# A change to a kernel

A Trainium2 kernel in Tile for eight cores. Each change is traced through the code before it is run; then its result is given, and at the end why.

## The inputs

From the reference program:

~~~python
D_MODEL = 1024
BATCH = 1
SEQ = 2048
DEPTH = 1
GLA_HEADS = 4
GLA_DK = 64
GLA_DV = 128
GLA_QK_WIDTH = GLA_HEADS * GLA_DK
GLA_WIDTH = GLA_HEADS * GLA_DV
GATE_RANK = 16
GATE_NORMALIZER = 16.0
CHUNK = 64
CONV_WIDTH = D_MODEL // 2
CONV_GROUPS = 8
CONV_K = 3
MIX_WIDTH = GLA_WIDTH + CONV_WIDTH
D_FF = int(math.ceil(8 * D_MODEL / 3 / 256) * 256)
NORM_EPS = 1e-6
COL_Q = GLA_QK_WIDTH
COL_K = GLA_QK_WIDTH
COL_V = GLA_WIDTH
COL_G = GLA_WIDTH
COL_A = GATE_RANK
COL_CB = CONV_WIDTH
COL_CC = CONV_WIDTH
COL_CH = CONV_WIDTH
IN_COLS = COL_Q + COL_K + COL_V + COL_G + COL_A + COL_CB + COL_CC + COL_CH
kernel_name = "hymba_gla_shortconv_block"
_drawn_inputs = setup_float32
def setup_float32(seed: int = 0) -> dict:
    key = jax.random.key(0)
    ks = jax.random.split(key, 16)
    f32 = jnp.float32
    n = lambda k, shape, scale: (jax.random.normal(k, shape, f32) * scale)
    return {
        "x": n(ks[0], (BATCH, SEQ, D_MODEL), 1.0),
        "norm1_g": 1.0 + n(ks[1], (DEPTH, D_MODEL), 0.02),
        "w_in": n(ks[2], (DEPTH, D_MODEL, IN_COLS), D_MODEL ** -0.5),
        "w_gate_up": n(ks[3], (DEPTH, GATE_RANK, GLA_QK_WIDTH), GATE_RANK ** -0.5),
        "b_gate": n(ks[4], (DEPTH, GLA_QK_WIDTH), 0.01),
        "gla_norm_g": 1.0 + n(ks[5], (DEPTH, GLA_DV), 0.02),
        "conv_w": n(ks[6], (DEPTH, CONV_K, CONV_WIDTH), CONV_K ** -0.5),
        "w_out": n(ks[7], (DEPTH, MIX_WIDTH, D_MODEL), MIX_WIDTH ** -0.5),
        "norm2_g": 1.0 + n(ks[8], (DEPTH, D_MODEL), 0.02),
        "w_ffn_gate": n(ks[9], (DEPTH, D_MODEL, D_FF), D_MODEL ** -0.5),
        "w_ffn_up": n(ks[10], (DEPTH, D_MODEL, D_FF), D_MODEL ** -0.5),
        "w_ffn_down": n(ks[11], (DEPTH, D_FF, D_MODEL), D_FF ** -0.5),
        "norm_f_g": 1.0 + n(ks[12], (D_MODEL,), 0.02),
    }
def setup_float32(seed=0):
    import zlib
    import numpy as np
    out = dict(_drawn_inputs(seed))
    spreads = {}
    factors = {'b_gate': 8.0, 'gla_norm_g': 6.834, 'norm2_g': 4.98, 'norm_f_g': 2.887}
    for name, (base, spread) in spreads.items():
        noise = np.random.default_rng([zlib.crc32(name.encode()), seed]).standard_normal(out[name].shape)
        drawn = base * np.exp(spread * noise) if base else spread * noise
        out[name] = __import__('jax').numpy.asarray(drawn.astype(out[name].dtype))
    for name, factor in factors.items():
        out[name] = (out[name] * factor).astype(out[name].dtype)
    return out
def setup_inputs():
    return {k: jnp.asarray(v).astype(jnp.bfloat16) for k, v in setup_float32(0).items()}
~~~

## The kernel

This version passes the check below.

~~~python
import numpy as np
import concourse.bass as bass
from concourse import mybir
from concourse.libnrt import PhysicalAddress
from concourse.replica_groups import get_dma_mask_from_physical, logical_to_physical_core_id
BF = mybir.dt.bfloat16
F32 = mybir.dt.float32
ACT = mybir.ActivationFunctionType
ALU = mybir.AluOpType
ENG = mybir.EngineType
D = 1024
FF = 2816
NB = FF // 128
EPS = 1e-6
CQ, CK, CV, CG, CA, CB, CC, CH = 0, 256, 512, 1024, 1536, 1552, 2064, 2576
GROUPS = [list(range(8))]
def input_shard_spec():
    return {}
def kernel(tc, ins, outs):
    with tc.sbuf_pool(name="P", bufs=1) as P, tc.sbuf_pool(name="F", bufs=1) as F, tc.sbuf_pool(
        name="W", bufs=1
    ) as W, tc.psum_pool(name="acc", bufs=4) as PA, tc.psum_pool(name="tp", bufs=2) as PT, tc.psum_pool(
        name="oo", bufs=1
    ) as PO, tc.manual_schedule(engines={ENG.PE, ENG.DVE, ENG.Activation, ENG.Pool, ENG.SP}):
        build(tc, ins, outs, P, F, W, PA, PT, PO)
def build(tc, ins, outs, P, F, W, PA, PT, PO):
    nc = tc.nc
    V, S, G, PE = nc.vector, nc.scalar, nc.gpsimd, nc.tensor
    out = outs[0]
    x = ins["x"]
    w_in, w_out = ins["w_in"][0], ins["w_out"][0]
    w_g, w_u, w_d = ins["w_ffn_gate"][0], ins["w_ffn_up"][0], ins["w_ffn_down"][0]
    SYNC = mybir.DependencyInfo(mybir.DependencyClass.Sync, mybir.DependencyReason.DATA)
    tab = np.zeros((8, 128, 17), np.float32)
    for r in range(8):
        tab[r, :, 0:8] = (np.arange(8) < r).astype(np.float32)
        tab[r, :, 8:16] = np.where(np.arange(8) < r, 0.0, -1e30)
        tab[r, :, 16] = float(r > 0)
    table = nc.inline_tensor(tab, name="rank_table")
    pid = nc.sync.partition_id()
    xs = [P.tile([128, D], BF, name=f"x{t}") for t in range(2)]
    xh = F.tile([2, D], BF, name="xh", offset=6144)
    hH = F.tile([2, D], BF, name="hH", offset=8192)
    for t in range(2):
        nc.sync.dma_start(out=xs[t][:], in_=x[0, bass.ds(pid * 256 + t * 128, 128), :])
    hoff = (pid * 256 + 2046) % 2048
    nc.sync.dma_start(out=xh[:], in_=x[0, bass.ds(hoff, 2), :])
    rk = P.tile([128, 17], F32, name="rk")
    nc.sync.dma_start(out=rk[:], in_=table[bass.ds(pid, 1), :, :].rearrange("o p c -> (o p) c"))
    off = 0
    def wt(shape, name, dt=BF, at=None):
        nonlocal off
        n = int(np.prod(shape[1:])) * mybir.dt.size(dt)
        o = off if at is None else at
        t = W.tile(shape, dt, name=name, offset=o)
        if at is None:
            off += (n + 63) // 64 * 64
        return t
    held_behind = []
    def load(t, in_):
        d = nc.sync.dma_start(out=t, in_=in_)
        for b in held_behind:
            tc.add_manual_dep(d.ins, b.ins.name, SYNC, reason="exchange_first")
    wi = w_in.rearrange("(o p) c -> p o c", p=128)
    win = {}
    for name, c0, n in [
        ("A", CA, 16), ("K", CK, 256), ("V", CV, 512), ("Q", CQ, 256),
        ("CH", CH, 512), ("CC", CC, 512), ("CB", CB, 512), ("G", CG, 512),
    ]:
        win[name] = (wt([128, 8, n], f"w{name}"), wi[:, :, c0 : c0 + n])
    for name in ("A", "K", "V", "Q", "CH", "CC"):
        load(win[name][0][:], win[name][1])
    wA, wK, wV, wQ, wCH, wCC, wCB, wG = (win[n][0] for n in ("A", "K", "V", "Q", "CH", "CC", "CB", "G"))
    rows1 = P.tile([8, 128], BF, name="rows1")
    rows = P.tile([23, 128], BF, name="rows")
    wup = P.tile([16, 256], BF, name="wup")
    gf = P.tile([128, D], BF, name="gf")
    ident = P.tile([128, 128], BF, name="ident")
    cmf = P.tile([128, 128], F32, name="cmf", tag="oj")
    causal = P.tile([128, 128], mybir.dt.uint16, name="causal")
    warm = P.tile([128, 128], BF, name="warm")
    one = P.tile([128, 1], F32, name="one")
    rst = P.tile([128, 2, 8], F32, name="rst")
    qz = P.tile([128, 2, 2, 256], BF, name="qz")
    pT = [P.tile([128, 4, 128], BF, name=f"pT{c}") for c in range(2)]
    V.memset(warm[:], 0.0)
    V.memset(ident[:], 0.0)
    V.memset(cmf[:], 1.0)
    V.memset(one[:], 1.0)
    mhalf = P.tile([128, 4], F32, name="mhalf")
    V.memset(mhalf[:], -0.5)
    V.memset(rst[:], 1.0)
    V.memset(rst[:, 1, 0:1], 0.0)
    V.memset(qz[:], 0.0)
    for c in range(2):
        V.memset(pT[c][:], 0.0)
    G.dma_start(out=rows1[:], in_=ins["norm1_g"][0].rearrange("(o p) -> o p", p=128))
    G.affine_select(
        out=ident[:], in_=ident[:], pattern=[[-1, 128]], compare_op=ALU.not_equal, fill=1.0, base=0, channel_multiplier=1
    )
    G.dma_start(out=rows[8:10, :], in_=ins["b_gate"][0].rearrange("(o p) -> o p", p=128))
    G.dma_start(out=wup[:], in_=ins["w_gate_up"][0])
    G.dma_start(out=rows[0:8, :], in_=ins["norm2_g"][0].rearrange("(o p) -> o p", p=128))
    G.dma_start(out=rows[10:22, :], in_=ins["conv_w"][0].rearrange("j (o p) -> (j o) p", p=128))
    G.dma_start(out=rows[22:23, :], in_=ins["gla_norm_g"][:, :])
    tiny = P.tile([128, 3], F32, name="tiny")
    S.activation(tiny[:, 0:1], warm[:, 0:1], ACT.Softplus)
    wp = PA.tile([128, 128], F32, name="acc")
    for _ in range(46):
        PE.matmul(wp[:], warm[:], warm[:], start=True, stop=True)
    njunk = [0]
    def junk_():
        njunk[0] += 1
        return P.tile([128, D], BF, name=f"junk{njunk[0]}", tag="junk")
    def rstd(r, ss, extra=EPS, ps0=0):
        n, w = ss.shape[0], ss.shape[-1]
        if extra:
            G.tensor_scalar(r, ss, extra, None, ALU.add)
            ss = r
        G.tensor_tensor(r, ss, mhalf[ps0 : ps0 + n, 0:w], ALU.pow)
    def sq_acc(src, acc, n, ps=128, ds_=slice(0, D)):
        S.activation(junk_()[0:ps, ds_], src, ACT.Square, scale=float(n) ** -0.5, accum_out=acc)
    hps = []
    def evac(dst, c0, pa, pb, g):
        cols = slice(c0, c0 + 128)
        V.tensor_tensor(dst[:, 0:5, cols], pa[:], g[:, 0:5].unsqueeze(2).to_broadcast([128, 5, 128]), ALU.mult)
        for o in range(5, 8):
            S.activation(dst[:, o, cols], pb[:, o - 5, :], ACT.Copy, scale=g[:, o : o + 1])
    def evac8(dst, src, g, c0, n, lo, nd, hi):
        if nd > lo:
            V.tensor_tensor(
                dst[:, lo:nd, c0 : c0 + n],
                src[:, lo:nd, 0:n],
                g[:, lo:nd].unsqueeze(2).to_broadcast([128, nd - lo, n]),
                ALU.mult,
            )
        for o in range(nd, hi):
            S.activation(dst[:, o, c0 : c0 + n], src[:, o, 0:n], ACT.Copy, scale=g[:, o : o + 1])
    hT = P.tile([128, 8, 258], BF, name="hT", tag="hT")
    ssn = P.tile([128, 5], F32, name="ssn")
    rsn = P.tile([128, 3], F32, name="rsn")
    h = [P.tile([128, D], BF, name=f"h_{t}", tag=f"h{t}") for t in range(2)]
    g1p = PT.tile([128, 8], BF, name="tp")
    PE.transpose(g1p[:], rows1[:], ident[0:8, 0:8])
    g1 = P.tile([128, 8], F32, name="g1")
    V.tensor_copy(g1[:], g1p[:])
    HF = D // 2
    for t in range(2):
        sq_acc(xs[t][:, 0:HF], ssn[:, 2 * t : 2 * t + 1], D, 128, slice(0, HF))
        V.tensor_tensor_reduce(
            h[t][:, HF:D], xs[t][:, HF:D], xs[t][:, HF:D], 1.0 / D, 0.0, ALU.mult, ALU.add, ssn[:, 2 * t + 1 : 2 * t + 2]
        )
        G.tensor_scalar(rsn[:, t : t + 1], ssn[:, 2 * t : 2 * t + 1], ssn[:, 2 * t + 1 : 2 * t + 2], EPS, ALU.add, ALU.add)
        rstd(rsn[:, t : t + 1], rsn[:, t : t + 1], 0.0)
    for t in range(2):
        hpa = PT.tile([128, 5, 128], BF, name="tp")
        hpb = PA.tile([128, 3, 128], BF, name="acc")
        V.tensor_scalar(h[t][:, HF:D], xs[t][:, HF:D], rsn[:, t : t + 1], None, ALU.mult)
        V.tensor_scalar(h[t][:, 0:HF], xs[t][:, 0:HF], rsn[:, t : t + 1], None, ALU.mult)
        for o in (5, 6, 7, 4, 0, 1, 2, 3):
            PE.transpose(hpb[:, o - 5, :] if o >= 5 else hpa[:, o, :], h[t][:, o * 128 : (o + 1) * 128], ident[:])
        hps.append((hpa, hpb))
    for t in range(2):
        evac(hT, 2 + t * 128, *hps[t], g1)
    sq_acc(xh[:], ssn[0:2, 4:5], D, 2)
    rstd(rsn[0:2, 2:3], ssn[0:2, 4:5])
    G.affine_select(
        out=cmf[:], in_=cmf[:], pattern=[[1, 128]], compare_op=ALU.is_ge, fill=0.0, base=0, channel_multiplier=-1
    )
    G.dma_start(out=gf[:], in_=ins["norm_f_g"][:].partition_broadcast(128))
    def mm_T(dst, w, c0, m, lo=2, hi=258):
        for o in range(8):
            PE.matmul(dst, w[:, o, c0 : c0 + m], hT[:, o, lo:hi], start=(o == 0), stop=(o == 7))
    def mm_tok(dst, w, t):
        for o in range(8):
            PE.matmul(dst, hT[:, o, 2 + t * 128 : 130 + t * 128], w[:, o, :], start=(o == 0), stop=(o == 7))
    ap_ = PA.tile([16, 256], F32, name="acc")
    kp = PA.tile([128, 2, 256], F32, name="acc")
    def half(dst, w, c0, m, t):
        cols = slice(t * 128, (t + 1) * 128)
        mm_T(dst[:, cols], w, c0, m, 2 + t * 128, 130 + t * 128)
    half(ap_[:], wA, 0, 16, 0)
    half(kp[:, 0, :], wK, 0, 128, 0)
    half(ap_[:], wA, 0, 16, 1)
    aT = P.tile([16, 256], BF, name="aT")
    V.tensor_copy(aT[:], ap_[:])
    half(kp[:, 0, :], wK, 0, 128, 1)
    svp = PT.tile([128, 23], BF, name="tp")
    PE.transpose(svp[:], rows[:], ident[0:23, 0:23])
    sv = P.tile([128, 23], F32, name="sv")
    V.tensor_copy(sv[:], svp[:])
    g2, gg = sv[:, 0:8], sv[:, 22:23]
    nbg = P.tile([128, 2], F32, name="nbg")
    V.tensor_scalar(nbg[:], sv[:, 8:10], -1.0, None, ALU.mult)
    V.tensor_scalar(hH[:], xh[:], rsn[0:2, 2:3], rk[0:2, 16:17], ALU.mult, ALU.mult)
    V.tensor_copy(causal[:], cmf[:])
    zp = PA.tile([128, 2, 256], F32, name="acc")
    for p in range(2):
        PE.matmul(zp[:, p, :], wup[:, p * 128 : (p + 1) * 128], aT[:], start=True, stop=True)
    mm_T(kp[:, 1, :], wK, 128, 128)
    hph = PT.tile([128, 8, 2], BF, name="tp")
    for o in range(8):
        PE.transpose(hph[:, o, :], hH[:, o * 128 : (o + 1) * 128], ident[0:2, 0:2])
    L = F.tile([128, 2, 256], F32, name="L", offset=0)
    B = F.tile([128, 2, 256], F32, name="B", offset=2048)
    Bc = F.tile([128, 2, 256], F32, name="Bc", offset=4096)
    E1 = F.tile([128, 2, 256], F32, name="E1", offset=6144)
    E2 = F.tile([128, 2, 256], F32, name="E2", offset=8192)
    for p in range(2):
        S.activation(L[:, p, :], zp[:, p, :], ACT.Softplus, bias=nbg[:, p : p + 1], scale=-1.0)
    S.activation(tiny[:, 1:2], L[:, 1, 0:1], ACT.Exp, scale=-1.0)
    snd = P.tile([128, 260], BF, name="snd")
    for p in range(2):
        V.tensor_tensor_scan(
            B[:, p, :], one[:].to_broadcast([128, 256]), L[:, p, :], 0.0, ALU.mult, ALU.add
        )
        for c in range(2):
            s = slice(c * 128, (c + 1) * 128)
            V.tensor_scalar(Bc[:, p, s], B[:, p, s], B[:, p, c * 128 + 63 : c * 128 + 64], None, ALU.subtract)
    v = P.tile([128, 2, 512], BF, name="v")
    def value(t):
        vp = PA.tile([128, 512], F32, name="acc")
        mm_tok(vp[:], wV, t)
        S.copy(v[:, t, :], vp[:])
    value(0)
    S.activation(E2[:], Bc[:], ACT.Exp, scale=1.0 / 16)
    value(1)
    kT = P.tile([128, 2, 256], BF, name="kT")
    V.tensor_tensor(kT[:], kp[:], E2[:], ALU.mult)
    evac8(hT, hph, g1, 0, 2, 0, 8, 8)
    df = P.tile([128, 4, 2], F32, name="df")
    ex = P.tile([128, 4, 2], F32, name="ex")
    et = P.tile([128, 2, 2], F32, name="et")
    V.tensor_copy(df[:, 0, :], Bc[:, :, 127])
    V.tensor_copy(df[:, 1, :], Bc[:, :, 255])
    V.tensor_copy(df[:, 2, :], B[:, :, 63])
    V.tensor_tensor(df[:, 3, :], B[:, :, 191], B[:, :, 127], ALU.subtract)
    V.tensor_copy(snd[:, 256:258], B[:, :, 255])
    V.tensor_tensor(snd[:, 258:260], B[:, :, 255], snd[:, 256:258], ALU.subtract)
    S.activation(ex[:], df[:], ACT.Exp, scale=-1.0 / 16)
    V.tensor_tensor(et[:, 0, :], ex[:, 0, :], ex[:, 2, :], ALU.mult)
    V.tensor_tensor(et[:, 1, :], ex[:, 1, :], ex[:, 3, :], ALU.mult)
    ktp = PT.tile([128, 2, 2, 128], BF, name="tp")
    ktok = P.tile([128, 2, 2, 128], BF, name="ktok")
    for c in range(2):
        for p in range(2):
            PE.transpose(ktp[:, c, p, :], kT[:, p, c * 128 : (c + 1) * 128], ident[:])
    S.copy(ktok[:], ktp[:])
    S.activation(E1[:], Bc[:], ACT.Exp, scale=-1.0 / 16)
    qp = PA.tile([128, 2, 256], F32, name="acc")
    mm_T(qp[:, 0, :], wQ, 0, 128)
    chs, us = [], []
    def conv_h(ct):
        hp_ = PA.tile([128, 258], F32, name="acc")
        mm_T(hp_[:], wCH, ct * 128, 128, 0, 258)
        t = P.tile([128, 258], BF, name=f"chs{ct}")
        S.copy(t[:], hp_[:])
        chs.append(t)
    KV = P.tile([128, 2, 2, 128], F32, name="KV")
    for c in range(2):
        tp_ = PA.tile([128, 2, 256], F32, name="acc")
        for p in range(2):
            PE.matmul(tp_[:, p, :], ktok[:, c, p, :], v[:, c, p * 256 : (p + 1) * 256], start=True, stop=True)
        for p in range(2):
            for hh in range(2):
                s = slice(hh * 64, hh * 64 + 64)
                src = tp_[s, p, hh * 128 : hh * 128 + 128]
                if c == 0:
                    S.activation(KV[s, c, p, :], src, ACT.Copy, scale=ex[s, c, p : p + 1])
                else:
                    V.tensor_scalar(KV[s, c, p, :], src, ex[s, c, p : p + 1], None, ALU.mult)
    mm_T(qp[:, 1, :], wQ, 128, 128)
    conv_h(0)
    for p in range(2):
        V.scalar_tensor_tensor(
            snd[:, p * 128 : (p + 1) * 128], KV[:, 0, p, :], et[:, 1, p : p + 1], KV[:, 1, p, :], ALU.mult, ALU.add
        )
    rcv = P.tile([128, 8, 260], BF, name="rcv")
    with tc.collective(replica_groups=GROUPS, shared_outs=[rcv[:]], sems=1) as cc:
        (rs,) = cc.sems
        inc = cc.remote_dma_broadcast_einops(rcv[:], snd[:], remote_sem=rs, repeat="R p f -> S p R f")
        cc.wait_inc(rs, inc, acquire=[rcv[:]])
        held_behind.append(cc.last_trigger)
    load(wCB[:], win["CB"][1])
    load(wG[:], win["G"][1])
    wO = wt([128, 8, D], "wO")
    wo_v = w_out.rearrange("(o p) c -> p o c", p=128)
    for hf in range(2):
        load(wO[:, 4 * hf : 4 * hf + 4, :], wo_v[:, 4 * hf : 4 * hf + 4, :])
    FC = [(0, 512), (512, 512), (1024, 512), (1536, 512), (2048, 512), (2560, 256)]
    wg_v = w_g.rearrange("(o p) c -> p o c", p=128)
    wu_v = w_u.rearrange("(o p) c -> p o c", p=128)
    g_start = off
    wGs, wUs = [], []
    def load_gu(i, at=None):
        c0, n = FC[i]
        a = wt([128, 8, n], f"wg{i}", at=at)
        load(a[:], wg_v[:, :, c0 : c0 + n])
        b = wt([128, 8, n], f"wu{i}", at=None if at is None else at + n * 16)
        load(b[:], wu_v[:, :, c0 : c0 + n])
        wGs.append(a)
        wUs.append(b)
    for i in range(4):
        load_gu(i)
    held_behind.clear()
    mT = P.tile([128, 8, 256], BF, name="mT")
    ys = {}
    def conv_c(ct):
        cp_ = PA.tile([128, 258], F32, name="acc")
        mm_T(cp_[:], wCC, ct * 128, 128, 0, 258)
        u = P.tile([128, 258], BF, name=f"u{ct}")
        V.tensor_tensor(u[:], cp_[:], chs[ct][:], ALU.mult)
        us.append(u)
    def cw(j, ct):
        return sv[:, 10 + j * 4 + ct : 11 + j * 4 + ct]
    def tap0(ct):
        ys[ct] = P.tile([128, 256], F32, name=f"yy{ct}", tag=f"yy{ct % 3}")
        S.activation(ys[ct][:], us[ct][:, 0:256], ACT.Copy, scale=cw(0, ct))
    yb = {}
    def tap1(ct):
        V.scalar_tensor_tensor(ys[ct][:], us[ct][:, 1:257], cw(1, ct), ys[ct][:], ALU.mult, ALU.add)
    def tap2(ct):
        yb[ct] = P.tile([128, 256], BF, name=f"y{ct}")
        V.scalar_tensor_tensor(yb[ct][:], us[ct][:, 2:258], cw(2, ct), ys[ct][:], ALU.mult, ALU.add)
    def conv_b(ct):
        bp_ = PA.tile([128, 256], F32, name="acc")
        mm_T(bp_[:], wCB, ct * 128, 128)
        V.tensor_tensor(mT[:, 4 + ct, :], bp_[:], yb[ct][:], ALU.mult)
    for p in range(2):
        for hh in range(2):
            s = slice(hh * 64, hh * 64 + 64)
            V.scalar_tensor_tensor(qz[s, p, hh, :], qp[s, p, :], 0.125, E1[s, p, :], ALU.mult, ALU.mult)
    conv_h(1)
    conv_h(2)
    tb = P.tile([128, 2, 8], F32, name="tb")
    cs = P.tile([128, 2, 8], F32, name="cs")
    wj = P.tile([128, 2, 8], F32, name="wj")
    ST = P.tile([128, 2, 128], F32, name="ST")
    Sc = P.tile([128, 2, 2, 128], BF, name="Sc")
    S1 = P.tile([128, 2, 128], F32, name="S1")
    wS = F.tile([128, 7, 128], F32, name="wS", offset=0)
    def prefix():
        V.tensor_tensor(
            tb[:],
            rcv[:, :, 256:258].rearrange("p j c -> p c j"),
            rcv[:, :, 258:260].rearrange("p j c -> p c j"),
            ALU.add,
        )
        V.tensor_tensor(tb[:], tb[:], rk[:, 0:8].unsqueeze(1).to_broadcast([128, 2, 8]), ALU.mult)
        V.tensor_tensor_scan(
            cs[:].rearrange("p a b -> p (a b)"),
            rst[:].rearrange("p a b -> p (a b)"),
            tb[:].rearrange("p a b -> p (a b)"),
            0.0,
            ALU.mult,
            ALU.add,
        )
        for p in range(2):
            V.scalar_tensor_tensor(tb[:, p, :], cs[:, p, :], cs[:, p, 7:8], rk[:, 8:16], ALU.subtract, ALU.add)
        S.activation(wj[:], tb[:], ACT.Exp, scale=1.0 / 16)
        S.activation(tiny[:, 2:3], wj[:, 0, 0:1], ACT.Silu)
        G.tensor_tensor(wS[:], rcv[:, 0:7, 128:256], wj[:, 1, 0:7].unsqueeze(2).to_broadcast([128, 7, 128]), ALU.mult)
        G.tensor_tensor(wS[:, 0:3, :], wS[:, 0:3, :], wS[:, 3:6, :], ALU.add)
        G.tensor_tensor(wS[:, 0, :], wS[:, 0, :], wS[:, 1, :], ALU.add)
        G.tensor_tensor(wS[:, 2, :], wS[:, 2, :], wS[:, 6, :], ALU.add)
        G.tensor_tensor(ST[:, 1, :], wS[:, 0, :], wS[:, 2, :], ALU.add)
    def cpred(c, sp):
        V.copy_predicated(
            pT[c][:], causal[:].unsqueeze(1).to_broadcast([128, 4, 128]), sp[:].rearrange("p a b c -> p (a b) c")
        )
    sps = []
    op = [PO.tile([128, 512], F32, name=f"o{c}") for c in range(2)]
    for c in range(2):
        s = slice(c * 128, (c + 1) * 128)
        sp = PA.tile([128, 2, 2, 128], F32, name="acc")
        for p in range(2):
            PE.matmul(sp[:, p, :, :], kT[:, p, s], qz[:, p, :, s], start=True, stop=True)
        sps.append(sp)
    conv_h(3)
    prefix()
    for c in range(2):
        cpred(c, sps[c])
    conv_c(0)
    tap0(0)
    for c in range(2):
        for hd in range(4):
            PE.matmul(
                op[c][:, hd * 128 : (hd + 1) * 128],
                pT[c][:, hd, :],
                v[:, c, hd * 128 : (hd + 1) * 128],
                start=(hd == 0),
                stop=False,
                skip_group_check=True,
            )
    def st0(j):
        if j == 0:
            V.tensor_scalar(ST[:, 0, :], rcv[:, 0, 0:128], wj[:, 0, 0:1], None, ALU.mult)
        else:
            V.scalar_tensor_tensor(
                ST[:, 0, :], rcv[:, j, 0:128], wj[:, 0, j : j + 1], ST[:, 0, :], ALU.mult, ALU.add
            )
    def sc(p, i):
        if i == 0:
            V.scalar_tensor_tensor(S1[:, p, :], ST[:, p, :], et[:, 0, p : p + 1], KV[:, 0, p, :], ALU.mult, ALU.add)
        elif i == 1:
            V.tensor_scalar(Sc[:, 0, p, :], ST[:, p, :], ex[:, 2, p : p + 1], None, ALU.mult)
        else:
            V.tensor_scalar(Sc[:, 1, p, :], S1[:, p, :], ex[:, 3, p : p + 1], None, ALU.mult)
    conv_c(1)
    tap0(1)
    st0(0)
    st0(1)
    tap1(0)
    st0(2)
    tap2(0)
    st0(3)
    conv_c(2)
    tap0(2)
    st0(4)
    tap1(1)
    st0(5)
    tap2(1)
    st0(6)
    conv_c(3)
    tap0(3)
    for i in range(3):
        for p in range(2):
            sc(p, i)
    ss4 = P.tile([128, 2, 4], F32, name="ss4")
    r4 = P.tile([128, 2, 4], F32, name="r4")
    def inter(t):
        s = slice(t * 128, (t + 1) * 128)
        for hd in range(4):
            PE.matmul(
                op[t][:, hd * 128 : (hd + 1) * 128],
                qz[:, hd // 2, hd % 2, s],
                Sc[:, t, hd // 2, :],
                start=False,
                stop=(hd == 3),
                skip_group_check=True,
            )
        oj = P.tile([128, 128], F32, name=f"oj{t}", tag="oj")
        for hd in range(4):
            S.activation(
                oj[:],
                op[t][:, hd * 128 : (hd + 1) * 128],
                ACT.Square,
                scale=128.0**-0.5,
                accum_out=ss4[:, t, hd : hd + 1],
            )
        rstd(r4[:, t, :], ss4[:, t, :])
    sg = P.tile([128, 2, 512], BF, name="sg")
    def gate(t):
        gp = PA.tile([128, 512], F32, name="acc")
        mm_tok(gp[:], wG, t)
        S.activation(sg[:, t, :], gp[:], ACT.Silu)
    def onorm(t):
        on = P.tile([128, 512], BF, name=f"on{t}")
        for hd in range(4):
            hs = slice(hd * 128, (hd + 1) * 128)
            V.scalar_tensor_tensor(on[:, hs], op[t][:, hs], r4[:, t, hd : hd + 1], sg[:, t, hs], ALU.mult, ALU.mult)
        return on
    def o_to_T(t, on):
        otp = PT.tile([128, 4, 128], BF, name="tp")
        for hd in range(4):
            PE.transpose(otp[:, hd, :], on[:, hd * 128 : (hd + 1) * 128], ident[:])
        V.tensor_scalar(mT[:, 0:4, t * 128 : (t + 1) * 128], otp[:], gg, None, ALU.mult)
    conv_b(0)
    tap1(2)
    tap2(2)
    conv_b(1)
    inter(0)
    tap1(3)
    tap2(3)
    inter(1)
    gate(0)
    conv_b(2)
    on0 = onorm(0)
    gate(1)
    o_to_T(0, on0)
    on1 = onorm(1)
    conv_b(3)
    x1 = [P.tile([128, D], F32, name=f"x1_{t}") for t in range(2)]
    h2T = P.tile([128, 8, 256], BF, name="h2T", tag="hT")
    ss2 = P.tile([128, 2, 4], F32, name="ss2")
    rs2 = P.tile([128, 2], F32, name="rs2")
    h2 = {}
    def proj(t, n, mid=None):
        s = slice(t * 128, (t + 1) * 128)
        mp = PA.tile([128, 512], F32, name="acc")
        for o in range(8):
            PE.matmul(mp[:], mT[:, o, s], wO[:, o, n * 512 : (n + 1) * 512], start=(o == 0), stop=(o == 7))
            if o == 2 and mid:
                mid()
        for q, (lo, hi) in enumerate([(0, 512)] if n == 0 else [(0, 256), (256, 512)]):
            ds_ = slice(n * 512 + lo, n * 512 + hi)
            V.tensor_tensor(x1[t][:, ds_], mp[:, lo:hi], xs[t][:, ds_], ALU.add)
            sq_acc(x1[t][:, ds_], ss2[:, t, n + q : n + q + 1], D, 128, ds_)
        if n == 0:
            V.tensor_scalar(ss2[:, t, 3:4], ss2[:, t, 0:1], EPS, None, ALU.add)
    def norm2_a(t):
        V.tensor_tensor(ss2[:, t, 3:4], ss2[:, t, 3:4], ss2[:, t, 1:2], ALU.add)
        G.tensor_tensor(ss2[:, t, 3:4], ss2[:, t, 3:4], ss2[:, t, 2:3], ALU.add)
        rstd(rs2[:, t : t + 1], ss2[:, t, 3:4], 0.0)
        hh = P.tile([128, D], BF, name=f"h2_{t}", tag=f"h{t}")
        V.tensor_scalar(hh[:, 0:640], x1[t][:, 0:640], rs2[:, t : t + 1], None, ALU.mult)
        S.activation(hh[:, 640:1024], x1[t][:, 640:1024], ACT.Copy, scale=rs2[:, t : t + 1])
        h2[t] = hh
    def norm2_b(t):
        pa = PT.tile([128, 5, 128], BF, name="tp")
        pb = PT.tile([128, 3, 128], BF, name="tp")
        for o in range(8):
            PE.transpose(pa[:, o, :] if o < 5 else pb[:, o - 5, :], h2[t][:, o * 128 : (o + 1) * 128], ident[:])
        evac(h2T, t * 128, pa, pb, g2)
    fT = F.tile([128, NB, 256], BF, name="fT", offset=0)
    nu = [0]
    def unit(f, t0, n):
        ci, c0 = f // 4, (f % 4) * 128
        gu = PA.tile([128, 2, n], F32, name="acc")
        for k, w in enumerate((wGs[ci], wUs[ci])):
            for o in range(8):
                PE.matmul(
                    gu[:, k, :], w[:, o, c0 : c0 + 128], h2T[:, o, t0 : t0 + n], start=(o == 0), stop=(o == 7)
                )
        sgt = P.tile([128, n], BF, name=f"sgt{nu[0]}", tag=f"sgt{nu[0] % 3}")
        nu[0] += 1
        S.activation(sgt[:], gu[:, 0, :], ACT.Silu)
        V.tensor_tensor(fT[:, f, t0 : t0 + n], gu[:, 1, :], sgt[:], ALU.mult)
    proj(0, 0)
    o_to_T(1, on1)
    proj(0, 1)
    norm2_a(0)
    proj(1, 0)
    proj(1, 1, mid=lambda: norm2_b(0))
    NS = 6
    unit(0, 0, 128)
    norm2_a(1)
    unit(1, 0, 128)
    unit(2, 0, 128)
    unit(3, 0, 128)
    norm2_b(1)
    unit(4, 0, 128)
    unit(5, 0, 128)
    load_gu(4, 0)
    load_gu(5, 16384)
    wd_v = w_d.rearrange("(o p) c -> p o c", p=128)
    wDs = []
    def load_d(a, b, at):
        t = wt([128, b - a, D], f"wD{a}", at=at)
        load(t[:], wd_v[:, a:b, :])
        wDs.extend((t, i) for i in range(b - a))
    load_d(0, 6, 24576)
    load_d(6, 12, 36864)
    for f in range(NS):
        unit(f, 128, 128)
    for f in range(NS, NB):
        unit(f, 0, 256)
    load_d(12, 20, g_start)
    load_d(20, 22, g_start + 16384)
    ev = [wt([128, 8, D], f"every{t}", at=g_start + 32768 + t * 16384) for t in range(2)]
    ov = out[0].rearrange("(r t p) d -> t p r d", r=8, t=2)
    with tc.collective(
        replica_groups=GROUPS, shared_outs=[ev[0][:], ev[1][:]], sems=6, alternate_barrier_sems=True
    ) as cc:
        def deliver(k, t, ps, fo):
            for arm in tc.SwitchCoreId([ENG.Pool, ENG.SP]):
                r = arm.logical % 8
                me = arm.pa.phys
                if r:
                    dst = logical_to_physical_core_id(arm.logical - r, arm.node_id_4)
                    to = PhysicalAddress.from_phys(dst, node_id=arm.node_id_4)
                    cc.remote_dma(
                        ev[t][ps, r, :],
                        fo[ps, :],
                        remote_sem=cc.sems[2 * k + r // 4],
                        pid=to.pnc,
                        routing_id=to.rid,
                        dma_engine_mask=get_dma_mask_from_physical(me, dst),
                    )
                else:
                    cc.wait_entry_barrier(synchronizes=[ev[t][ps]])
                    nc.sync.dma_start(out=ov[t][ps, 0, :], in_=fo[ps, :])
                    for g, rs in enumerate((range(1, 4), range(4, 8))):
                        total = 0
                        for q in rs:
                            peer = logical_to_physical_core_id(arm.logical + q, arm.node_id_4)
                            total += get_dma_mask_from_physical(peer, me).bit_count()
                        sl = slice(rs[0], rs[-1] + 1)
                        cc.wait_inc(cc.sems[2 * k + g], total, acquire=[ev[t][ps, sl, :]])
                        nc.sync.dma_start(out=ov[t][ps, sl, :], in_=ev[t][ps, sl, :])
        yT = P.tile([128, 8, 128], BF, name="yT")
        xg = wt([128, 896], "xg", F32, at=0)
        fo1 = P.tile([128, D], BF, name="fo_1", tag="h1")
        parts = [(0, 2), (2, 4), (4, 6), (6, 7), (7, 8)]
        LAST = len(parts) - 1
        st = {}
        def down_mm(b, i):
            if i == 0:
                st[b] = dict(
                    ss=P.tile([128, 6], F32, name=f"ssl{b}"),
                    rf=P.tile([128, 1], F32, name=f"rfl{b}"),
                )
            lo, hi = parts[i]
            acc = PA.tile([128, hi - lo, 64], F32, name="acc")
            for o in range(lo, hi):
                for f in range(NB):
                    PE.matmul(
                        acc[:, o - lo, :],
                        wDs[f][0][:, wDs[f][1], o * 128 : (o + 1) * 128],
                        fT[:, f, 128 + 64 * b : 192 + 64 * b],
                        start=(f == 0),
                        stop=(f == NB - 1),
                    )
            if i == LAST:
                V.tensor_copy(yT[:, lo:hi, 64 * b : 64 * b + 64], acc[:])
            else:
                S.copy(yT[:, lo:hi, 64 * b : 64 * b + 64], acc[:])
        def down_tok(b, i):
            lo, hi = parts[i]
            ps = slice(64 * b, 64 * b + 64)
            tpb, ss = PT.tile([128, hi - lo, 128], BF, name="tp"), st[b]["ss"]
            top = 64 * b + 64
            for o in range(lo, hi):
                PE.transpose(tpb[0:top, o - lo, :], yT[:, o, 0:top], ident[:])
            ds_ = slice(lo * 128, hi * 128)
            xv = x1[1][ps, ds_]
            x3 = xv.rearrange("p (o d) -> p o d", d=128)
            V.tensor_tensor(x3, tpb[ps], x3, ALU.add)
            S.activation(junk_()[ps, ds_], xv, ACT.Square, scale=1.0 / 32, accum_out=ss[ps, i : i + 1])
            if i < LAST:
                G.tensor_tensor(xg[ps, ds_], xv, gf[ps, ds_], ALU.mult)
            if i == 0:
                G.tensor_scalar(ss[ps, 5:6], ss[ps, 0:1], EPS, None, ALU.add)
            else:
                G.tensor_tensor(ss[ps, 5:6], ss[ps, 5:6], ss[ps, i : i + 1], ALU.add)
            if i == LAST:
                rf = st[b]["rf"]
                rstd(rf[ps, :], ss[ps, 5:6], 0.0, 64 * b)
                V.tensor_scalar(fo1[ps, 0:512], xg[ps, 0:512], rf[ps, :], None, ALU.mult)
                S.activation(fo1[ps, 512:896], xg[ps, 512:896], ACT.Copy, scale=rf[ps, :])
                V.scalar_tensor_tensor(
                    fo1[ps, 896:1024], x1[1][ps, 896:1024], rf[ps, :], gf[ps, 896:1024], ALU.mult, ALU.mult
                )
        ssf = P.tile([128, 3], F32, name="ssf")
        fo = P.tile([128, D], BF, name="fo_0", tag="h0")
        for n in range(2):
            ns = slice(n * 512, (n + 1) * 512)
            dp = PA.tile([128, 512], F32, name="acc")
            for f in range(NB):
                PE.matmul(
                    dp[:], fT[:, f, 0:128], wDs[f][0][:, wDs[f][1], ns], start=(f == 0), stop=(f == NB - 1)
                )
            V.tensor_tensor(x1[0][:, ns], dp[:], x1[0][:, ns], ALU.add)
            sq_acc(x1[0][:, ns], ssf[:, n : n + 1], D, 128, ns)
        V.tensor_scalar(ssf[:, 2:3], ssf[:, 0:1], ssf[:, 1:2], EPS, ALU.add, ALU.add)
        rstd(ssf[:, 0:1], ssf[:, 2:3], 0.0)
        for n in range(2):
            ns = slice(n * 512, (n + 1) * 512)
            V.scalar_tensor_tensor(fo[:, ns], x1[0][:, ns], ssf[:, 0:1], gf[:, ns], ALU.mult, ALU.mult)
        down_mm(0, 0)
        deliver(0, 0, slice(0, 128), fo)
        steps = [(b, i) for b in range(2) for i in range(LAST + 1)]
        for prev, cur in zip(steps, steps[1:]):
            down_mm(*cur)
            down_tok(*prev)
            if prev == (0, LAST):
                deliver(1, 1, slice(0, 64), fo1)
        down_tok(1, LAST)
        deliver(2, 1, slice(64, 128), fo1)
~~~

## The check

Each version is built for the chip and then run in the instruction-level simulator with its race detector on. The run must end, and the outputs must be finite and agree with the reference within bounds. A version can fail by a data race, a semaphore race, a deadlock, NaN or inf, wrong values, a read of memory that it has not written, or a refusal by the build. The simulator fills memory that was never written with NaN and refuses most reads of bytes that still belong to an earlier tile. Tile gives a tile its slot at its first write; tiles of one tag take their slots in the order in which the code first writes them, while other ready work may be reordered; a deadlock over slots is found when the kernel is built.

## Change 1, to the kernel above

~~~diff
--- before.py
+++ after.py
@@ -37,16 +37,9 @@
         tab[r, :, 8:16] = np.where(np.arange(8) < r, 0.0, -1e30)
         tab[r, :, 16] = float(r > 0)
     table = nc.inline_tensor(tab, name="rank_table")
-    pid = nc.sync.partition_id()
     xs = [P.tile([128, D], BF, name=f"x{t}") for t in range(2)]
     xh = F.tile([2, D], BF, name="xh", offset=6144)
-    hH = F.tile([2, D], BF, name="hH", offset=8192)
-    for t in range(2):
-        nc.sync.dma_start(out=xs[t][:], in_=x[0, bass.ds(pid * 256 + t * 128, 128), :])
-    hoff = (pid * 256 + 2046) % 2048
-    nc.sync.dma_start(out=xh[:], in_=x[0, bass.ds(hoff, 2), :])
     rk = P.tile([128, 17], F32, name="rk")
-    nc.sync.dma_start(out=rk[:], in_=table[bass.ds(pid, 1), :, :].rearrange("o p c -> (o p) c"))
     off = 0
     def wt(shape, name, dt=BF, at=None):
         nonlocal off
@@ -57,8 +50,8 @@
             off += (n + 63) // 64 * 64
         return t
     held_behind = []
-    def load(t, in_):
-        d = nc.sync.dma_start(out=t, in_=in_)
+    def load(t, in_, eng=nc.sync):
+        d = eng.dma_start(out=t, in_=in_)
         for b in held_behind:
             tc.add_manual_dep(d.ins, b.ins.name, SYNC, reason="exchange_first")
     wi = w_in.rearrange("(o p) c -> p o c", p=128)
@@ -68,7 +61,21 @@
         ("CH", CH, 512), ("CC", CC, 512), ("CB", CB, 512), ("G", CG, 512),
     ]:
         win[name] = (wt([128, 8, n], f"w{name}"), wi[:, :, c0 : c0 + n])
-    for name in ("A", "K", "V", "Q", "CH", "CC"):
+    def load_half(name, hf, eng=nc.sync):
+        o = slice(4 * hf, 4 * hf + 4)
+        load(win[name][0][:, o, :], win[name][1][:, o, :], eng)
+    load(win["A"][0][:], win["A"][1], S)
+    load_half("K", 0, S)
+    pid = nc.sync.partition_id()
+    for t in range(2):
+        nc.sync.dma_start(out=xs[t][:], in_=x[0, bass.ds(pid * 256 + t * 128, 128), :])
+    load_half("K", 1)
+    hoff = (pid * 256 + 2046) % 2048
+    nc.sync.dma_start(out=xh[:], in_=x[0, bass.ds(hoff, 2), :])
+    nc.sync.dma_start(out=rk[:], in_=table[bass.ds(pid, 1), :, :].rearrange("o p c -> (o p) c"))
+    for hf in range(2):
+        load_half("V", hf)
+    for name in ("Q", "CH", "CC"):
         load(win[name][0][:], win[name][1])
     wA, wK, wV, wQ, wCH, wCC, wCB, wG = (win[n][0] for n in ("A", "K", "V", "Q", "CH", "CC", "CB", "G"))
     rows1 = P.tile([8, 128], BF, name="rows1")
@@ -106,7 +113,7 @@
     tiny = P.tile([128, 3], F32, name="tiny")
     S.activation(tiny[:, 0:1], warm[:, 0:1], ACT.Softplus)
     wp = PA.tile([128, 128], F32, name="acc")
-    for _ in range(46):
+    for _ in range(33):
         PE.matmul(wp[:], warm[:], warm[:], start=True, stop=True)
     njunk = [0]
     def junk_():
@@ -138,32 +145,33 @@
             S.activation(dst[:, o, c0 : c0 + n], src[:, o, 0:n], ACT.Copy, scale=g[:, o : o + 1])
     hT = P.tile([128, 8, 258], BF, name="hT", tag="hT")
     ssn = P.tile([128, 5], F32, name="ssn")
-    rsn = P.tile([128, 3], F32, name="rsn")
-    h = [P.tile([128, D], BF, name=f"h_{t}", tag=f"h{t}") for t in range(2)]
+    msn = P.tile([128, 3], F32, name="msn")
+    rsn = P.tile([128, 2], F32, name="rsn")
+    rso = P.tile([128, 2], F32, name="rso")
+    r2 = P.tile([128, 3], F32, name="r2")
+    r2b = P.tile([128, 3, 2], BF, name="r2b")
     g1p = PT.tile([128, 8], BF, name="tp")
     PE.transpose(g1p[:], rows1[:], ident[0:8, 0:8])
     g1 = P.tile([128, 8], F32, name="g1")
     V.tensor_copy(g1[:], g1p[:])
     HF = D // 2
-    for t in range(2):
+    def ssq(t):
         sq_acc(xs[t][:, 0:HF], ssn[:, 2 * t : 2 * t + 1], D, 128, slice(0, HF))
         V.tensor_tensor_reduce(
-            h[t][:, HF:D], xs[t][:, HF:D], xs[t][:, HF:D], 1.0 / D, 0.0, ALU.mult, ALU.add, ssn[:, 2 * t + 1 : 2 * t + 2]
+            junk_()[:, HF:D], xs[t][:, HF:D], xs[t][:, HF:D], 1.0 / D, 0.0, ALU.mult, ALU.add, ssn[:, 2 * t + 1 : 2 * t + 2]
         )
-        G.tensor_scalar(rsn[:, t : t + 1], ssn[:, 2 * t : 2 * t + 1], ssn[:, 2 * t + 1 : 2 * t + 2], EPS, ALU.add, ALU.add)
-        rstd(rsn[:, t : t + 1], rsn[:, t : t + 1], 0.0)
+        G.tensor_scalar(msn[:, t : t + 1], ssn[:, 2 * t : 2 * t + 1], ssn[:, 2 * t + 1 : 2 * t + 2], EPS, ALU.add, ALU.add)
+        rstd(rsn[:, t : t + 1], msn[:, t : t + 1], 0.0)
     for t in range(2):
         hpa = PT.tile([128, 5, 128], BF, name="tp")
         hpb = PA.tile([128, 3, 128], BF, name="acc")
-        V.tensor_scalar(h[t][:, HF:D], xs[t][:, HF:D], rsn[:, t : t + 1], None, ALU.mult)
-        V.tensor_scalar(h[t][:, 0:HF], xs[t][:, 0:HF], rsn[:, t : t + 1], None, ALU.mult)
         for o in (5, 6, 7, 4, 0, 1, 2, 3):
-            PE.transpose(hpb[:, o - 5, :] if o >= 5 else hpa[:, o, :], h[t][:, o * 128 : (o + 1) * 128], ident[:])
+            PE.transpose(hpb[:, o - 5, :] if o >= 5 else hpa[:, o, :], xs[t][:, o * 128 : (o + 1) * 128], ident[:])
         hps.append((hpa, hpb))
+    ssq(0)
     for t in range(2):
         evac(hT, 2 + t * 128, *hps[t], g1)
-    sq_acc(xh[:], ssn[0:2, 4:5], D, 2)
-    rstd(rsn[0:2, 2:3], ssn[0:2, 4:5])
+    ssq(1)
     G.affine_select(
         out=cmf[:], in_=cmf[:], pattern=[[1, 128]], compare_op=ALU.is_ge, fill=0.0, base=0, channel_multiplier=-1
     )
@@ -174,17 +182,23 @@
     def mm_tok(dst, w, t):
         for o in range(8):
             PE.matmul(dst, hT[:, o, 2 + t * 128 : 130 + t * 128], w[:, o, :], start=(o == 0), stop=(o == 7))
-    ap_ = PA.tile([16, 256], F32, name="acc")
     kp = PA.tile([128, 2, 256], F32, name="acc")
+    ap_ = PA.tile([128, 2, 16], F32, name="acc")
+    atok = P.tile([128, 2, 16], BF, name="atok")
     def half(dst, w, c0, m, t):
         cols = slice(t * 128, (t + 1) * 128)
         mm_T(dst[:, cols], w, c0, m, 2 + t * 128, 130 + t * 128)
-    half(ap_[:], wA, 0, 16, 0)
-    half(kp[:, 0, :], wK, 0, 128, 0)
-    half(ap_[:], wA, 0, 16, 1)
+    for t in range(2):
+        half(kp[:, 0, :], wK, 0, 128, t)
+        half(kp[:, 1, :], wK, 128, 128, t)
+        mm_tok(ap_[:, t, :], wA, t)
+        V.tensor_scalar(atok[:, t, :], ap_[:, t, :], rsn[:, t : t + 1], None, ALU.mult)
+    V.reciprocal(r2[:, 0:2], msn[:, 0:2])
+    atp = PT.tile([16, 2, 128], BF, name="tp")
+    for t in range(2):
+        PE.transpose(atp[:, t, :], atok[:, t, :], ident[:])
     aT = P.tile([16, 256], BF, name="aT")
-    V.tensor_copy(aT[:], ap_[:])
-    half(kp[:, 0, :], wK, 0, 128, 1)
+    V.tensor_copy(aT[:].rearrange("p (t n) -> p t n", t=2), atp[:])
     svp = PT.tile([128, 23], BF, name="tp")
     PE.transpose(svp[:], rows[:], ident[0:23, 0:23])
     sv = P.tile([128, 23], F32, name="sv")
@@ -192,15 +206,23 @@
     g2, gg = sv[:, 0:8], sv[:, 22:23]
     nbg = P.tile([128, 2], F32, name="nbg")
     V.tensor_scalar(nbg[:], sv[:, 8:10], -1.0, None, ALU.mult)
-    V.tensor_scalar(hH[:], xh[:], rsn[0:2, 2:3], rk[0:2, 16:17], ALU.mult, ALU.mult)
-    V.tensor_copy(causal[:], cmf[:])
+    v = P.tile([128, 2, 512], BF, name="v")
+    vps = [PA.tile([128, 512], F32, name="acc") for _ in range(1)]
+    def value_mm(t, lo, hi):
+        for o in range(lo, hi):
+            PE.matmul(
+                vps[t][:], hT[:, o, 2 + t * 128 : 130 + t * 128], wV[:, o, :], start=(o == 0), stop=(o == 7)
+            )
+    value_mm(0, 0, 2)
     zp = PA.tile([128, 2, 256], F32, name="acc")
     for p in range(2):
         PE.matmul(zp[:, p, :], wup[:, p * 128 : (p + 1) * 128], aT[:], start=True, stop=True)
-    mm_T(kp[:, 1, :], wK, 128, 128)
+    value_mm(0, 2, 8)
     hph = PT.tile([128, 8, 2], BF, name="tp")
     for o in range(8):
-        PE.transpose(hph[:, o, :], hH[:, o * 128 : (o + 1) * 128], ident[0:2, 0:2])
+        PE.transpose(hph[:, o, :], xh[:, o * 128 : (o + 1) * 128], ident[0:2, 0:2])
+    vps.append(PA.tile([128, 512], F32, name="acc"))
+    value_mm(1, 0, 8)
     L = F.tile([128, 2, 256], F32, name="L", offset=0)
     B = F.tile([128, 2, 256], F32, name="B", offset=2048)
     Bc = F.tile([128, 2, 256], F32, name="Bc", offset=4096)
@@ -209,6 +231,9 @@
     for p in range(2):
         S.activation(L[:, p, :], zp[:, p, :], ACT.Softplus, bias=nbg[:, p : p + 1], scale=-1.0)
     S.activation(tiny[:, 1:2], L[:, 1, 0:1], ACT.Exp, scale=-1.0)
+    sq_acc(xh[:], ssn[0:2, 4:5], D, 2)
+    G.tensor_scalar(msn[0:2, 2:3], ssn[0:2, 4:5], EPS, None, ALU.add)
+    G.tensor_scalar(rso[:], rsn[:], 128.0**-0.5, None, ALU.mult)
     snd = P.tile([128, 260], BF, name="snd")
     for p in range(2):
         V.tensor_tensor_scan(
@@ -217,17 +242,14 @@
         for c in range(2):
             s = slice(c * 128, (c + 1) * 128)
             V.tensor_scalar(Bc[:, p, s], B[:, p, s], B[:, p, c * 128 + 63 : c * 128 + 64], None, ALU.subtract)
-    v = P.tile([128, 2, 512], BF, name="v")
-    def value(t):
-        vp = PA.tile([128, 512], F32, name="acc")
-        mm_tok(vp[:], wV, t)
-        S.copy(v[:, t, :], vp[:])
-    value(0)
-    S.activation(E2[:], Bc[:], ACT.Exp, scale=1.0 / 16)
-    value(1)
+    for t in range(2):
+        S.activation(v[:, t, :], vps[t][:], ACT.Copy, scale=r2[:, t : t + 1])
+        if t == 0:
+            S.activation(E2[:], Bc[:], ACT.Exp, scale=1.0 / 16)
     kT = P.tile([128, 2, 256], BF, name="kT")
     V.tensor_tensor(kT[:], kp[:], E2[:], ALU.mult)
     evac8(hT, hph, g1, 0, 2, 0, 8, 8)
+    V.tensor_copy(causal[:], cmf[:])
     df = P.tile([128, 4, 2], F32, name="df")
     ex = P.tile([128, 4, 2], F32, name="ex")
     et = P.tile([128, 2, 2], F32, name="et")
@@ -249,12 +271,20 @@
     S.activation(E1[:], Bc[:], ACT.Exp, scale=-1.0 / 16)
     qp = PA.tile([128, 2, 256], F32, name="acc")
     mm_T(qp[:, 0, :], wQ, 0, 128)
+    V.reciprocal(r2[0:2, 2:3], msn[0:2, 2:3])
+    V.tensor_tensor(r2[0:2, 2:3], r2[0:2, 2:3], rk[0:2, 16:17], ALU.mult)
+    V.tensor_copy(r2b[:, 0:2, 0], r2[:, 0:2])
+    V.tensor_tensor(r2b[:, 0:2, 1], r2[:, 0:2], r2b[:, 0:2, 0], ALU.subtract)
+    V.tensor_copy(r2b[0:2, 2, 0:1], r2[0:2, 2:3])
+    V.tensor_tensor(r2b[0:2, 2, 1:2], r2[0:2, 2:3], r2b[0:2, 2, 0:1], ALU.subtract)
+    R2 = P.tile([128, 258], F32, name="R2")
     chs, us = [], []
     def conv_h(ct):
         hp_ = PA.tile([128, 258], F32, name="acc")
         mm_T(hp_[:], wCH, ct * 128, 128, 0, 258)
         t = P.tile([128, 258], BF, name=f"chs{ct}")
         S.copy(t[:], hp_[:])
+        G.tensor_tensor(t[:], t[:], R2[:], ALU.mult)
         chs.append(t)
     KV = P.tile([128, 2, 2, 128], F32, name="KV")
     for c in range(2):
@@ -270,11 +300,22 @@
                 else:
                     V.tensor_scalar(KV[s, c, p, :], src, ex[s, c, p : p + 1], None, ALU.mult)
     mm_T(qp[:, 1, :], wQ, 128, 128)
+    rp = PA.tile([128, 258], F32, name="acc")
+    for c0, n, t in ((0, 2, 2), (2, 128, 0), (130, 128, 1)):
+        for i in range(2):
+            PE.matmul(
+                rp[:, c0 : c0 + n],
+                r2b[0:n, t, i : i + 1].to_broadcast([n, 128]),
+                ident[0:n, 0:n],
+                start=(i == 0),
+                stop=(i == 1),
+            )
     conv_h(0)
     for p in range(2):
         V.scalar_tensor_tensor(
             snd[:, p * 128 : (p + 1) * 128], KV[:, 0, p, :], et[:, 1, p : p + 1], KV[:, 1, p, :], ALU.mult, ALU.add
         )
+    V.tensor_copy(R2[:], rp[:])
     rcv = P.tile([128, 8, 260], BF, name="rcv")
     with tc.collective(replica_groups=GROUPS, shared_outs=[rcv[:]], sems=1) as cc:
         (rs,) = cc.sems
@@ -330,8 +371,8 @@
         for hh in range(2):
             s = slice(hh * 64, hh * 64 + 64)
             V.scalar_tensor_tensor(qz[s, p, hh, :], qp[s, p, :], 0.125, E1[s, p, :], ALU.mult, ALU.mult)
-    conv_h(1)
-    conv_h(2)
+    for ct in range(1, 4):
+        conv_h(ct)
     tb = P.tile([128, 2, 8], F32, name="tb")
     cs = P.tile([128, 2, 8], F32, name="cs")
     wj = P.tile([128, 2, 8], F32, name="wj")
@@ -376,7 +417,6 @@
         for p in range(2):
             PE.matmul(sp[:, p, :, :], kT[:, p, s], qz[:, p, :, s], start=True, stop=True)
         sps.append(sp)
-    conv_h(3)
     prefix()
     for c in range(2):
         cpred(c, sps[c])
@@ -406,26 +446,27 @@
             V.tensor_scalar(Sc[:, 0, p, :], ST[:, p, :], ex[:, 2, p : p + 1], None, ALU.mult)
         else:
             V.tensor_scalar(Sc[:, 1, p, :], S1[:, p, :], ex[:, 3, p : p + 1], None, ALU.mult)
+    for j in range(4):
+        st0(j)
     conv_c(1)
     tap0(1)
-    st0(0)
-    st0(1)
+    st0(4)
     tap1(0)
-    st0(2)
+    st0(5)
     tap2(0)
-    st0(3)
+    st0(6)
     conv_c(2)
     tap0(2)
-    st0(4)
+    for p in range(2):
+        sc(p, 0)
     tap1(1)
-    st0(5)
+    for p in range(2):
+        sc(p, 1)
     tap2(1)
-    st0(6)
+    for p in range(2):
+        sc(p, 2)
     conv_c(3)
     tap0(3)
-    for i in range(3):
-        for p in range(2):
-            sc(p, i)
     ss4 = P.tile([128, 2, 4], F32, name="ss4")
     r4 = P.tile([128, 2, 4], F32, name="r4")
     def inter(t):
@@ -445,7 +486,7 @@
                 oj[:],
                 op[t][:, hd * 128 : (hd + 1) * 128],
                 ACT.Square,
-                scale=128.0**-0.5,
+                scale=rso[:, t : t + 1],
                 accum_out=ss4[:, t, hd : hd + 1],
             )
         rstd(r4[:, t, :], ss4[:, t, :])
@@ -453,7 +494,7 @@
     def gate(t):
         gp = PA.tile([128, 512], F32, name="acc")
         mm_tok(gp[:], wG, t)
-        S.activation(sg[:, t, :], gp[:], ACT.Silu)
+        S.activation(sg[:, t, :], gp[:], ACT.Silu, scale=rsn[:, t : t + 1])
     def onorm(t):
         on = P.tile([128, 512], BF, name=f"on{t}")
         for hd in range(4):
@@ -494,7 +535,9 @@
                 mid()
         for q, (lo, hi) in enumerate([(0, 512)] if n == 0 else [(0, 256), (256, 512)]):
             ds_ = slice(n * 512 + lo, n * 512 + hi)
-            V.tensor_tensor(x1[t][:, ds_], mp[:, lo:hi], xs[t][:, ds_], ALU.add)
+            V.scalar_tensor_tensor(
+                x1[t][:, ds_], mp[:, lo:hi], rsn[:, t : t + 1], xs[t][:, ds_], ALU.mult, ALU.add
+            )
             sq_acc(x1[t][:, ds_], ss2[:, t, n + q : n + q + 1], D, 128, ds_)
         if n == 0:
             V.tensor_scalar(ss2[:, t, 3:4], ss2[:, t, 0:1], EPS, None, ALU.add)
~~~

### Trace

1. The hunks in order.
 - Input loads: wA and K half 0 go on the ScalarE queue; x, K half 1, xh, rk, V halves, Q, CH and CC on SP. `hH` is gone.
 - Warm-up: 33 matmuls instead of 46.
 - Norm 1: `msn`, `rso`, `r2`, `r2b` are new, and `rsn` is [128,2] now. Raw `xs` is transposed and the rstd factor is deferred.
 - A projection becomes token-major: `ap_` [128,2,16], `atok`, `atp` (tag tp), `aT`.
 - `vps` and `value_mm` replace `value`; `v` is scaled by `r2`.
 - xh square sum, `rso`, `r2[0:2,2]`, `r2b`, and `R2` through PSUM `rp`.
 - `conv_h` multiplies by `R2`; `conv_h(3)` moves up; st0/sc are reordered.
 - `oj` Square scale, gate scale and proj residual take `rsn`/`rso`.

2. Algebra. Write h = r·g·x per token, so hT now holds g·x. Values: v should carry r, but carries r2 = 1/msn = r². The keys kT carry no r, so k·v carries r² = (r from k)(r from v), the correct product for KV and the intra-chunk terms. Queries carry no r, so o is short by r per query token. The norm uses ss4 with scale `rso` = r/sqrt(128), giving mean((r·o)²), and r4 is its rstd. `onorm` gives o·r4·sg, short by r. sg = Silu(gp·rsn) is right. So mT rows 0:4 are short by r.

3. Conv half: u = cp·chs. The true u is r²·CC·CH, and `chs` is multiplied by R2 = r² per token, so u is right. conv_b lacks r per token, so rows 4:8 are also short by r. proj computes mp·rsn + xs, which restores it for both halves. The algebra closes.

4. Gate path: `atok` = ap_·rsn per token, with tokens on partitions. The bf16 transpose into `atp` [16,2,128] uses in [128,16] and ident [128,128]; it matches aT[16,256] viewed with t=2. Closed by `V.tensor_copy(aT[:].rearrange(...), atp[:])`.

5. Halo: `hH` had rk[…,16] and r; now raw xh is transposed. The mask goes into r2[0:2,2:3] through `rk[0:2, 16:17]`, so R2 columns 0:2 are 0 on rank 0. chs there becomes finite·0 = 0, and u columns 0:2 vanish. On other ranks r² of the halo row is used. Only u uses columns 0:2, as the other projections start at lo=2. Closed.

6. R2 broadcast: lhsT = r2b[0:n,t,i:i+1] broadcast to [n,128], rhs = ident[0:n,0:n], so out[m,j] = r2b[j]. Two bf16 parts (value and remainder) sum to near fp32. Indices: (0,2,t=2), (2,128,t=0), (130,128,t=1), total 258. Each group opens with start=True in one bank; that clears bits for the whole bank, but the earlier group has already finished with its second matmul, so no open sum is lost. Lhs step 0 in the free dimension is a plain element step. The unwritten rows of r2b[:,2,:] beyond 2 are not read, since n=2. r2[:,2] beyond row 2 is likewise unread.

7. Accumulation in shared banks for `kp` and `ap_`. kp is [128,2,256] fp32 = 2048 bytes, one bank. Sequence t=0: kp[:,0,0:128], then kp[:,1,0:128], then ap_; t=1: the other columns. Each group runs its eight matmuls to the end before the next start. Closed. `value_mm(0,0,2)` opens a group in vps[0], the zp matmuls intervene in another acc slot, then `value_mm(0,2,8)` resumes; each acc tile owns a bank, so no clear crosses.

8. Slots of acc, bufs 4. First writes in order: wp, hpb0, hpb1, kp, ap_, vps0, zp, vps1, qp, tp_0, tp_1, rp or conv_h(0). ap_ takes wp's slot after warm-up. vps0 takes hpb0's slot, released by evac(0); zp takes hpb1's after evac(1). vps1 needs kp's slot under rotation, or any free slot: ap_ is free after atok. kp is read at kT, which needs E2, from Bc, from L, from zp. If strict rotation made vps1 wait on kp: order is wp(0), hpb0(1), hpb1(2), kp(3), ap_(0), vps0(1), zp(2), vps1(3). vps1 would wait for kT; kT needs E2, whose activation follows the v copy of vps0 only. That copy needs r2 and vps0, not vps1, and is issued before the v copy of vps1 on ScalarE. So no cycle.

9. Continue under strict rotation: qp takes ap_'s slot, tp_0 vps0's, tp_1 zp's. rp takes vps1's, conv_h(0) the next one. On PE: tp_0 and tp_1 come before qp part 1, then rp, then conv_h(0). With qp held until qz, conv_h(0) needs tp_0's slot if free-order; if rotation forces qp's slot: order qp(0), tp_0(1), tp_1(2), rp(3), hp_0(0). hp_0 on qp's slot waits for the qz reads, on DVE. Does DVE before qz wait on hp_0? The snd operations need KV and et; `V.tensor_copy(R2[:], rp[:])` needs rp, which is written earlier on PE. Then come qz operations, needing qp and E1. None waits on hp_0, so no cycle either way.

10. tp pool, bufs 2: g1p, hpa0, hpa1, atp, svp, hph, ktp. hpa1 needs g1p's copy; atp needs evac(0). svp needs evac(1). hph needs atp's copy to aT. ktp needs svp's copy. DVE issues g1 copy, ssq(0) reduce, evac(0), evac(1), ssq(1), atok, reciprocal, aT copy, sv copy in that order. Do PE and DVE wait crosswise? atok(0) waits on mm_tok(0), preceding nothing blocked. No cycle.

11. junk_ tag: one slot, in `ssq` alternating between ScalarE Square writes on [:,0:HF] and a DVE write on [:,HF:D]. Each reuse waits on an earlier reader on the other engine only, as in `ssq(1)`: ScalarE's Square waits for DVE's ssq(0) reduce, which has no wait back on it. No cycle.

12. F pool offsets: E1 lies at 6144, over `xh` (6144 to 8192). xh's readers are now the eight transposes into `hph` and `sq_acc(xh[:], …)`. Both are written before `S.activation(E1[:], …)`, so their release comes first. E2 at 8192 now has no predecessor there before it.

13. New names and `rsn`, who writes before the first read: msn, rsn by GpSimd before atok and `V.reciprocal(r2[:, 0:2], msn[:, 0:2])`; r2[:,0:2] before the v copies; rso before inter; r2b before the rp matmuls. R2 is different. `R2 = P.tile(...)` is followed by the definition of `conv_h`, whose body has `G.tensor_tensor(t[:], t[:], R2[:], ALU.mult)`. Which call runs first, and where is R2 written? The only write is `V.tensor_copy(R2[:], rp[:])`.

14. Order of the Python text after `mm_T(qp[:, 1, :], wQ, 128, 128)`: the six rp matmuls, then `conv_h(0)`, then two snd operations, then `V.tensor_copy(R2[:], rp[:])`. So conv_h(0) records its GpSimd read of R2 while R2 has no writer. Dependencies are tracked as instructions are traced, so this pair is a read followed by a write: the copy is held behind the GpSimd multiply, not the reverse. No line makes chs0's multiply wait for the copy.

15. Could the two engines run the other way by luck? The read-before-write edge makes the DVE copy wait for the multiply, so the multiply always meets unwritten bytes. R2 also has no slot at that read, since a slot comes with the first write. Calls conv_h(1) to conv_h(3) come after the copy and read proper values. Only chs0 is hit; its bytes would be NaN in simulated memory, going on to u0, y0 and mT if the read itself were not stopped.

16. Remaining places: the DMA starts on ScalarE are HWDGE, legal per the Trainium skill's DMA page. `atok` reads PSUM on DVE, legal; GpSimd's multiply touches SBUF only. The st0/sc order keeps each ST and S1 write ahead of its reader: st0(6) precedes sc(p,0), sc(p,0) precedes sc(p,2).

17. Weighing: algebra, slots and banks close. The one fault is certain on every schedule: conv_h(0) reads R2 ahead of its only write. The forecast is a read of memory never written. A build refusal over the slotless tile, or NaN carried downstream, is the less likely form of the same fault.

Verdict before the run: it reads memory that it has not written, or goes out of bounds (chance of passing: 4 in 100).

### Result

The version read memory that it had not written, or went out of bounds.

~~~text
concourse.bass_interp.WorkerFailure: Worker process crashed during simulation: 1 (exit code 1), 2 (exit code 1), 3 (exit code 1), 4 (exit code 1), 5 (exit code 1), 6 (exit code 1), 7 (exit code 1), 8 (exit code 1)
Worker 1 raised RuntimeError: Attempt to read data for sbuf tensor R2_419 (id: 62) accessed memory that's uninitialized
(The other workers' errors are in this exception's `raised`, and on stderr.)
~~~

## Trying a fix

Steps 13 to 15 found this fault: R2_419 in the message is `R2`, which `conv_h(0)` reads before `V.tensor_copy(R2[:], rp[:])`, its only write. The repair traces that call after the copy, leaving both `snd` operations ahead of the copy on VectorE.

~~~diff
--- before.py
+++ after.py
@@ -311,5 +311,4 @@
                 stop=(i == 1),
             )
-    conv_h(0)
     for p in range(2):
         V.scalar_tensor_tensor(
@@ -317,4 +316,5 @@
         )
     V.tensor_copy(R2[:], rp[:])
+    conv_h(0)
     rcv = P.tile([128, 8, 260], BF, name="rcv")
     with tc.collective(replica_groups=GROUPS, shared_outs=[rcv[:]], sems=1) as cc:
~~~

The copy writes all 258 columns of `R2` from the six finished matmuls, and all four `conv_h` calls then read after it. The order on PE and VectorE stays as it was; Pool's first multiply now waits for the copy, which waits for nothing on Pool that comes later. No tile is added. What remains is a value or slot fault that the crash hid, but the algebra and the four `acc` slots close. Chance of passing: 88 in 100.

The patched version passed the check.

The run confirms that the patched version passes; it was not run on a chip. The patch cures the fault: each `conv_h` multiply now follows the write of `R2`. No part of the change is lost. The first multiply on Pool now also comes after both `snd` operations, which stand ahead of the copy on VectorE. The other three calls already stood after the copy, so no further place needs mending.

## Why change 1 failed

The deciding rule is Tile's: dependencies come from the access history in the order in which the code traces them, so a read traced first has no earlier write to wait for. Before the change these lines were safe because `conv_h` filled `chs` with `S.copy(t[:], hp_[:])` alone and read no shared factor.

By the code, a chip would be harmed too: the multiply would use whatever bytes lay in that SBUF slot, `chs[0]` would be wrong, and so would `us[0]` and `mT[:, 4, :]`. That is not run.

The trace in hindsight. The forecast of the failing version was right, and steps 13 and 14 decided it.

Step 9 is false where it says of the DVE work before `qz`, "None waits on hp_0". By step 14's own edge the `R2` copy waits for the multiply, which needs `S.copy(t[:], hp_[:])` from `hp_0`. Under the strict rotation that step supposes (`hp_0` in `qp`'s slot), `hp_0` would wait for `qz`, and `qz` sits behind that copy on DVE: a cycle.

The result settles that doubt, since the failing version was built and simulated. It likewise settles step 17's possible build refusal, and step 15's NaN path: the run stopped at the read. In the patched version the copy no longer waits for the multiply, so that edge is gone.

Step 11 is false where it says that each reuse of the `junk` slot waits on "an earlier reader on the other engine only". No line reads a `junk` tile, so a reuse waits for an earlier writer, and in `proj` that writer is always ScalarE itself. Its finding of no cycle does not turn on this.

To carry over. When a change adds a tile that a helper function reads, find the writes that fill the bytes the helper reads and check that they come before the first call of the helper that reads those bytes, not merely before most of the calls.
